# A change to a kernel

A Trainium2 kernel in Tile. Each change is traced through the code before it is run; then its result is given, and at the end why.

## The inputs

From the reference program:

~~~python
D_MODEL = 1024
BATCH = 1
SEQ = 512
DEPTH = 1
CONV_CH = 512
CONV_WIDTH = 31
N_HEADS = 8
N_KV_HEADS = 2
HEAD_DIM = 64
WINDOW = 128
ATTN_BLOCK = 128
N_GROUPS = 4
EXPERTS_PER_GROUP = 8
N_EXPERTS = N_GROUPS * EXPERTS_PER_GROUP
EXPERT_TOP_K = 2
D_FF_EXPERT = 512
MOE_BLOCK = 128
NORM_EPS = 1e-6
Q_DIM = N_HEADS * HEAD_DIM
KV_DIM = N_KV_HEADS * HEAD_DIM
IN_COLS = 2 * CONV_CH + Q_DIM + 2 * KV_DIM + 2 * D_MODEL
GDN_HEADS = 4
GDN_HEAD_DIM = 128
GDN_WIDTH = GDN_HEADS * GDN_HEAD_DIM
GDN_CONV = 4
GDN_CHUNK = 64
NSA_HEADS = 8
NSA_KV_GROUPS = 2
NSA_GROUP_HEADS = NSA_HEADS // NSA_KV_GROUPS
NSA_HEAD_DIM = 64
NSA_WIDTH = NSA_HEADS * NSA_HEAD_DIM
NSA_KV_WIDTH = NSA_KV_GROUPS * NSA_HEAD_DIM
CMP_BLOCK = 32
CMP_STRIDE = 16
CMP_HIDDEN = 128
SEL_BLOCK = 64
SEL_COUNT = 16
WINDOW_2 = 512
Q_BLOCK = 128
ROPE_THETA = 500000.0
ROPE_DIM = NSA_HEAD_DIM // 4
FORCED_SCORE = 1000.0
NEG_INF = -1e30
FFN_HIDDEN = -(-8 * D_MODEL // (3 * 256)) * 256
def setup_inputs(seed=0):
    out = dict(first_inputs(seed))
    for name, value in second_inputs(seed + 1).items():
        if name != "x":
            out[name + "_2"] = value
    return out
def setup_inputs(seed=0):
    import zlib
    import numpy as np
    out = dict(_drawn_inputs(seed))
    spreads = {}
    factors = {'g_mix': 3.058,
     'ln_conv_b': 3.007,
     'sinks': 4.038,
     'b_group': 8.911,
     'b_expert': 3.918,
     'mix_norm_gain_2': 4.753,
     'gdn_out_norm_gain_2': 7.884,
     'cmp_pos_k_2': 64.0,
     'cmp_pos_v_2': 64.0,
     'ffn_norm_gain_2': 13.988,
     'b_dw': 3.466}
    for name, (base, spread) in spreads.items():
        noise = np.random.default_rng([zlib.crc32(name.encode()), seed]).standard_normal(out[name].shape)
        drawn = base * np.exp(spread * noise) if base else spread * noise
        out[name] = jnp.asarray(drawn.astype(out[name].dtype))
    for name, factor in factors.items():
        out[name] = (out[name] * factor).astype(out[name].dtype)
    return out
~~~

## The kernel

This version passes the check below. Parts that the changes do not touch are left out, as marked.

~~~python
from collections import deque
import numpy as np
import concourse.bass as bass
import concourse.tile as tile
from concourse import mybir
F32 = mybir.dt.float32
F32R = mybir.dt.float32r
BF16 = mybir.dt.bfloat16
AF = mybir.ActivationFunctionType
ALU = mybir.AluOpType
AX = mybir.AxisListType
PSUM = bass.MemoryType.PSUM
P = 128
S = 512
D = 1024
NT = S // P
KD = D // P
EPS = 1e-6
NEG = -1e30
def _constants():
    c = {}
    k = np.arange(P)
    c["ident"] = np.eye(P)
    bias = np.zeros((P, 8, 256))
    q = k[:, None]
    j = np.arange(256)[None, :]
    rel = 128 + q - j
    ok = (rel >= 0) & (rel < 128)
    for h in range(8):
        slope = np.float32(2.0 ** (-(h + 1)))
        bias[:, h] = np.where(ok, -(slope * rel.astype(np.float32)), NEG)
    c["swa_bias"] = bias.reshape(P, 2048)
# ... lines 33 to 42 stand in the diff
    c["same"] = same
    c["gmask"] = np.where(c["cum"], 0.0, NEG)
    c["nmask"] = np.where(k[None, :] <= k[:, None], 0.0, NEG)
    lev = np.zeros((P, 6, P))
    for i in range(6):
        b = 1 << i
        hi, lo = k[None, :], k[:, None]
        lev[:, i] = (hi // (2 * b) == lo // (2 * b)) & (hi // b % 2 == 1) & (lo // b % 2 == 0)
    c["lev"] = lev.reshape(P, 768)
    e = np.zeros((P, 2, 2, 64))
# ... lines 53 to 55 left out
    c["dup"] = e.reshape(P, 256)
    rot = np.zeros((P, P))
    for g in range(2):
        for d in range(8):
            rot[g * 64 + 8 + d, g * 64 + d] = -1.0
            rot[g * 64 + d, g * 64 + 8 + d] = 1.0
    c["rot"] = rot
    t = np.arange(S)
    n = np.arange(32)
    vis = (16 * n[None, :] + 31 <= t[:, None]) & (n[None, :] < 31)
    c["cmask"] = np.where(vis, 0.0, NEG).reshape(NT, P, 32).transpose(1, 0, 2).reshape(P, 128)
    c["cvis"] = vis[:P]
    inv = np.float32(500000.0) ** (-np.arange(8, dtype=np.float32) / np.float32(8))
    ang = t.astype(np.float32)[None, :] * inv.astype(np.float32)[:, None]
    cos, sin = np.ones((2, 64, S), np.float32), np.zeros((2, 64, S), np.float32)
    for half in range(2):
        cos[:, half * 8:half * 8 + 8] = np.cos(ang)
        sin[:, half * 8:half * 8 + 8] = np.sin(ang)
    c["cos"] = cos.reshape(P, S)
    c["sin"] = sin.reshape(P, S)
# ... lines 76 to 82 stand in the diff
    _COFF[_n] = (_o, _CONST[_n].shape[1])
    _o += _CONST[_n].shape[1]
_NC = _o
_PV = {}
# ... lines 87 to 96 left out
def _layout(inputs):
    f = {n: np.asarray(a) for n, a in inputs.items()}
    out = {}
    out["x"] = f["x"].reshape(S, D)
    out["cst"] = np.concatenate([_CONST[n] for n in _CORDER], axis=1)
    def cols(a):
        return np.ascontiguousarray(a.reshape(-1, P).T)
    pv = {
        "w_dw": f["w_dw"][0, :, 0, :].reshape(31, 4, P).transpose(2, 1, 0).reshape(P, 124),
# ... lines 106 to 108 left out
        "gdn_conv_w": f["gdn_conv_w_2"][0].reshape(4, 12, P).transpose(2, 1, 0).reshape(P, 48),
        "out_norm_gain": cols(f["gdn_out_norm_gain_2"][0]),
        "pos_k": f["cmp_pos_k_2"][0].reshape(16, P).T,
        "pos_v": f["cmp_pos_v_2"][0].reshape(16, P).T,
    }
    out["pv"] = np.concatenate([pv[n] for n in _PV], axis=1)
    rv = {"sinks": f["sinks"][0], "router_b": np.concatenate([f["b_group"][0], f["b_expert"][0]]),
# ... lines 116 to 122 stand in the diff
    for n in ["w_in", "w_branch_gdn", "w_branch_nsa", "w_out", "w_gate_up", "w_down"]:
        out[n + "_2"] = f[n + "_2"][0]
    out["rows_a"] = np.concatenate([f["g_mix"][0], f["g_ffn"][0]])[None, :]
    out["rows_b"] = np.concatenate([f["g_final"], f["mix_norm_gain_2"][0]])[None, :]
    out["rows_c"] = np.concatenate([f["ffn_norm_gain_2"][0], f["final_norm_gain_2"]])[None, :]
    out["router"] = np.concatenate([f["w_group"][0], f["w_expert"][0]], axis=1).reshape(P, 8 * 36)
    for n in ["w_gate", "w_up", "w_down", "w_in", "w_conv_out", "w_attn_out", "w_out"]:
        out[n] = f[n][0]
    return {n: np.ascontiguousarray(a) for n, a in out.items()}
class Net:
    def __init__(self, tc, I, O, dbg=None):
        self.tc, self.nc, self.I, self.O = tc, tc.nc, I, O
# ... lines 135 to 145 left out
    def tap(self, name, ap):
        if name in self.dbg:
            self.nc.sync.dma_start(out=self.dbg[name], in_=ap)
    def ps(self):
        return self.psp.tile([P, 512], F32, tag="ps", name=self.nm("ps"))
    def ck(self, shape, dt=F32):
        return self.ckp.tile(shape, dt, tag="ck", name=self.nm("ck"))
    def small(self, shape, tag, dt=F32, bufs=None):
        return self.smp.tile(shape, dt, tag=tag, name=self.nm(tag), bufs=bufs)
# ... lines 155 to 169 left out
        for g, src in enumerate(srcs):
# ... lines 171 to 206 left out
    def after(self, n, fn):
        self.timers.append([n, fn])
# ... lines 209 to 227 left out
    def begin(self, n):
        ws = [self.next_w() for _ in range(n)]
        ps = [self.ps() for _ in range(n)]
        def half(i):
# ... lines 232 to 244 left out
    def halves(self, then):
        st = {}
        def first():
            st["w"], st["p"] = self.next_w(), self.ps()
            self.mm3(st["p"], *st["w"], self.xh, self.xl, KD, ks=range(KD // 2))
        def second():
            self.mm3(st["p"], *st["w"], self.xh, self.xl, KD, ks=range(KD // 2, KD))
            then(st["p"])
        return [first, second]
    def mm3(self, ps, wh, wl, xh, xl, K, cols=slice(None), ks=None):
        mm = self.nc.tensor.matmul
# ... lines 256 to 260 left out
    def hilo(self, src, h, l, scale=None, bias_engine=None):
# ... lines 262 to 275 left out
    def sumsq(self, x, scratch):
        ss = self.small([P, 1], "ss", bufs=4)
        self.nc.scalar.activation(out=scratch, in_=x, func=AF.Square, accum_out=ss)
        return ss
    def inv_rms(self, ss, width=D, r=None):
        v = self.small(list(ss.shape), "v%d" % ss.shape[-1], bufs=4)
        self.nc.vector.tensor_scalar(out=v, in0=ss, scalar1=1.0 / width, scalar2=EPS, op0=ALU.mult, op1=ALU.add)
        if r is None:
            r = self.small(list(ss.shape), "r%d" % ss.shape[-1], bufs=4)
        return self.rsqrt(v, r)
# ... lines 286 to 289 left out
    def turn(self, xs, t):
        for c in range(2):
            pt = self.ps()
# ... lines 293 to 322 left out
        cm = self.cp.tile([P, 160], F32, name="cmask")
# ... lines 324 to 331 left out
    def cst(self, n):
        o, w = _COFF[n]
        return self.I["cst"][:, o:o + w]
    def run(self):
        tc, nc, I = self.tc, self.nc, self.I
        from contextlib import ExitStack
        with ExitStack() as es:
            self.es = es
            self.cp = es.enter_context(tc.tile_pool(name="const", bufs=1))
            self.ckp = es.enter_context(tc.tile_pool(name="ck", bufs=19))
# ... lines 342 to 345 left out
            rows = I["rows_a"].rearrange("o (a d) -> o a d", a=2)
# ... lines 347 to 350 left out
            self.ones = self.cp.tile([P, P], F32, name="ones")
            nc.gpsimd.memset(self.ones, 1.0)
            self.eps = self.cp.tile([P, 1], F32, name="eps")
# ... lines 354 to 365 left out
    def more_loads(self):
        tc, nc, I = self.tc, self.nc, self.I
        rows = I["rows_a"].rearrange("o (a d) -> o a d", a=2)
# ... lines 369 to 393 left out
    def phase_a(self):
        nc, I = self.nc, self.I
# ... lines 396 to 408 left out
        for t2 in range(2):
            xs = self.ck([P, 2, D])
            ss = self.small([P, 2], "ss2")
# ... lines 412 to 430 left out
        for r_ in range(4):
            self.evac(q[:, r_], self.proj())
            if r_ == 0:
                pt = self.ps()
# ... lines 435 to 447 left out
        def tap(c, o):
            def go():
                if o == 0:
                    nc.vector.tensor_scalar(out=y[:, c], in0=v[:, c], scalar1=wdw[:, c, 30:31],
                                            scalar2=self.pv("b_dw")[:, c:c + 1], op0=ALU.mult, op1=ALU.add)
                else:
                    nc.vector.scalar_tensor_tensor(out=y[:, c, o:], in0=v[:, c, :512 - o], scalar=wdw[:, c, 30 - o:31 - o],
                                                   in1=y[:, c, o:], op0=ALU.mult, op1=ALU.add)
            return go
# ... lines 457 to 474 left out
        gates = {}
# ... lines 476 to 498 left out
        self.out_proj(Seg(mh), Seg(ml), done=self.tokens, then=self.logits)
# ... lines 500 to 509 left out
        nc, I = self.nc, self.I
        mm = nc.tensor.matmul
        kT = kv[:, 0]
        V = kv[:, 2].rearrange("p (t c) -> p t c", t=NT)
        bias = self.ck([P, 8, 256])
# ... lines 515 to 571 left out
    def conv_norm(self, y):
        nc = self.nc
        mm = nc.tensor.matmul
# ... lines 575 to 587 left out
        rs = self.small([P, 512], "sg", bufs=7)
# ... lines 589 to 592 left out
        for c in range(4):
            nc.vector.tensor_tensor(out=y[:, c], in0=y[:, c], in1=rs, op=ALU.mult)
            nc.scalar.activation(out=y[:, c], in_=y[:, c], func=AF.Silu, scale=self.pv("ln_conv_g")[:, c:c + 1],
                                 bias=self.pv("ln_conv_b")[:, c:c + 1])
# ... lines 597 to 600 left out
        nc, I = self.nc, self.I
# ... lines 602 to 626 left out
    def tokens(self, t):
# ... lines 628 to 633 left out
        nc.scalar.activation(out=k["xT"][:, t % 2].rearrange("p k q -> p (k q)"), in_=self.h[:, t], func=AF.Square,
                             accum_out=k["ss"][:, t % 2:t % 2 + 1])
        nc.vector.tensor_tensor(out=x.rearrange("p k q -> p q k"), in0=self.h[:, t].rearrange("p (q k) -> p q k", k=8),
                                in1=self.rows[:, 1].rearrange("p (q k) -> p q k", k=8), op=ALU.mult)
    def logits(self, t):
        nc = self.nc
        mm = nc.tensor.matmul
# ... lines 641 to 646 left out
        for c in range(2):
            pt = self.ps()
# ... lines 649 to 673 left out
        nc, I = self.nc, self.I
        mm = nc.tensor.matmul
        tt, ts_ = nc.vector.tensor_tensor, nc.vector.tensor_scalar
        U = self.route_c[:, 0:128]
        slots = self.route_c[:, 128:192]
# ... lines 679 to 702 left out
    def route(self, lg, U, slots, desc):
        nc = self.nc
        mm = nc.tensor.matmul
        tt, ts_ = nc.vector.tensor_tensor, nc.vector.tensor_scalar
# ... lines 707 to 720 left out
        tt(out=ge, in0=gl, in1=bc(gm, 4), op=ALU.subtract)
        nc.scalar.activation(out=ge, in_=ge, func=AF.Exp)
        pg = self.small([P, NT], "pg")
# ... lines 724 to 729 left out
        tt(out=el.rearrange("p t (g e) -> p t g e", g=4), in0=lg[:, :, 4:36].rearrange("p t (g e) -> p t g e", g=4),
           in1=pen[:, :, :, None].to_broadcast([P, NT, 4, 8]), op=ALU.add)
# ... lines 732 to 739 left out
        tt(out=e2, in0=m2, in1=m1, op=ALU.subtract)
# ... lines 741 to 744 left out
        tt(out=w1, in0=w1, in1=pg, op=ALU.mult)
        tt(out=e2, in0=e2, in1=w1, op=ALU.mult)
        M = self.small([P, NT, 32], "M")
        tt(out=M, in0=hot1, in1=hot2, op=ALU.add)
# ... lines 749 to 752 left out
        pr = self.ps()
# ... lines 754 to 756 left out
        tt(out=wt, in0=hot1, in1=bc(w1, 32), op=ALU.mult)
        tt(out=hot2, in0=hot2, in1=bc(e2, 32), op=ALU.mult)
        tt(out=wt, in0=wt, in1=hot2, op=ALU.add)
# ... lines 760 to 763 left out
        self.slots = slots
        pc = self.ps()
        tt(out=C[:, 0], in0=C[:, 3], in1=M[:, 3], op=ALU.add)
# ... lines 767 to 773 left out
    def overflow(self):
        nc, tc, I = self.nc, self.tc, self.I
        mm, tt = nc.tensor.matmul, nc.vector.tensor_tensor
        full = nc.values_load(self.full[0:1, 0:1], min_val=0, max_val=S)
        with tc.If(full > 64):
# ... lines 779 to 786 left out
            for t2 in range(2):
                x = ws[t2]
                tt(out=x, in0=self.xnh[t2].bitcast(F32), in1=self.xnl[t2].bitcast(F32), op=ALU.add)
                for k in range(KD):
                    pt = self.ps()
# ... lines 792 to 794 left out
            with tc.For_i(0, 32, 1) as e:
                hot = self.small([P, 32], "hot", bufs=1)
                nc.vector.tensor_scalar(out=hot, in0=self.route_c[:, 192:224], scalar1=left, scalar2=None, op0=ALU.is_equal)
                sel = self.small([P, NT, 32], "sel", bufs=1)
# ... lines 799 to 813 left out
                for half in range(2):
                    fs = slice(half * 512, half * 512 + 512)
# ... lines 816 to 823 left out
    def gather(self, qd, quad):
        nc = self.nc
        mm = nc.tensor.matmul
# ... lines 827 to 832 left out
        for k2 in range(4):
            pg = self.ps()
# ... lines 835 to 842 left out
    def gather_back(self, qd, quad):
# ... lines 844 to 847 left out
        for j in range(2):
# ... lines 849 to 852 left out
            pt = self.ps()
# ... lines 854 to 860 left out
        mm = nc.tensor.matmul
        ps = {}
# ... lines 863 to 877 left out
    def down(self, i, hm, q):
        nc = self.nc
        mm = nc.tensor.matmul
        pt = self.ps()
# ... lines 882 to 885 left out
        py = [self.ps() for _ in range(2)]
        for jj in range(2):
            w = [self.chunks.pop(("w_down", 2 * i + a, jj)) for a in range(2)]
            for j in range(2):
                for half in range(2):
                    for a in range(2):
                        ss = slice(a * 64, a * 64 + 64)
# ... lines 893 to 897 left out
        for half in range(2):
            fs = slice(half * 512, half * 512 + 512)
            self.hilo(py[half], q["yh"][:, i % 2, fs], q["yl"][:, i % 2, fs], scale=q["ws"][:, i % 2:i % 2 + 1])
    def combine(self, q, pairs, done=None):
        nc = self.nc
        mm = nc.tensor.matmul
        for t in range(NT):
            for half in range(2):
                fs = slice(half * 512, half * 512 + 512)
                pc = self.ps()
                for j in pairs:
                    l = q["ohT"][:, j, t * P:(t + 1) * P]
                    mm(pc, l, q["yh"][:, j, fs], start=j == pairs[0], stop=False)
                    mm(pc, l, q["yl"][:, j, fs], start=False, stop=j == pairs[-1])
                nc.vector.tensor_tensor(out=self.h[:, t, fs], in0=self.h[:, t, fs], in1=pc, op=ALU.add)
            if done:
                done(t)
    def s2(self, shape=(P, 512), dt=F32):
        return self.small(list(shape), "s2", dt, bufs=9)
    def start_b(self):
        nc, I = self.nc, self.I
        self.c = c = dict(self.c)
# ... lines 920 to 926 stand in the diff
        nc.scalar.activation(out=self.cp.tile([P, 1], F32, name="root"), in_=self.eps, func=AF.Sqrt)
        self.wi2 = I["w_in_2"].rearrange("(k p) f -> p k f", p=P)
        wi = self.wi2
        self.plan.append(self.misc_w)
# ... lines 931 to 938 left out
        gb, wb = self.cols(wi, 4384, KD), self.cols(Rows4(I["w_branch_nsa_2"]), 0, KD, 512, self.rows4)
        self.plan.extend(gb[:2])
        for f in range(KD):
# ... lines 942 to 950 stand in the diff
    def block2(self, q):
        nc = self.nc
        ts_ = nc.vector.tensor_scalar
        xs = [self.ck([P, 2, D]) for _ in range(2)]
        ss, v, r = ([self.cp.tile([P, 2, 2], F32, name=self.nm(n)) for _ in range(2)] for n in ("b_ss", "b_v", "b_r"))
        self.new_x()
        def stats(t):
            h, x, s = self.h[:, t], xs[t // 2][:, t % 2], ss[t // 2]
            nc.scalar.activation(out=x, in_=h, func=AF.Square, accum_out=s[:, 0, t % 2:t % 2 + 1])
            nc.vector.tensor_tensor(out=h, in0=h, in1=self.rows[:, 0], op=ALU.mult)
            nc.scalar.activation(out=x, in_=h, func=AF.Square, accum_out=s[:, 1, t % 2:t % 2 + 1])
        def pair(t2):
            s, v_, r_ = ss[t2], v[t2], r[t2]
            iv = self.small([P, 2], "iv")
            ts_(out=v_[:, 0], in0=s[:, 0], scalar1=1.0 / D, scalar2=EPS, op0=ALU.mult, op1=ALU.add)
            nc.vector.reciprocal(out=iv, in_=v_[:, 0])
            ts_(out=v_[:, 1], in0=s[:, 1], scalar1=1.0 / D, scalar2=None, op0=ALU.mult)
# ... lines 968 to 992 left out
        nc, I = self.nc, self.I
        self.in_b = True
        tt = nc.vector.tensor_tensor
# ... lines 996 to 1006 left out
        self.out_proj(Seg(mh), Seg(ml), done=self.ffn_x, then=self.ffn_t)
# ... lines 1008 to 1023 left out
    def misc(self):
        nc, I, c = self.nc, self.I, self.c
        mm, tt = nc.tensor.matmul, nc.vector.tensor_tensor
        ts_ = nc.vector.tensor_scalar
        keep = lambda n, w: self.cbp.tile([P, NT, w], F32, name=n)
        s = lambda n: self.small([P, NT, 4], n, bufs=1)
# ... lines 1030 to 1053 stand in the diff
            ea = self.small([P, 4], "ea", bufs=1)
            nc.scalar.activation(out=ea, in_=self.rv("a_log"), func=AF.Exp)
            nc.scalar.activation(out=g, in_=u, func=AF.Ln)
            ts_(out=az, in0=u, scalar1=-1.0, scalar2=None, op0=ALU.add)
            tt(out=e, in0=e, in1=az, op=ALU.subtract)
            nc.vector.reciprocal(out=u, in_=u)
            tt(out=e, in0=e, in1=u, op=ALU.mult)
            tt(out=g, in0=g, in1=e, op=ALU.add)
# ... lines 1062 to 1082 stand in the diff
            tt(out=self.be, in0=self.be, in1=self.beta, op=ALU.mult)
        self.after(2, one)
# ... lines 1085 to 1096 stand in the diff
            for h in range(4):
                ch = part * 4 + h
                p = self.proj()
                self.tick()
                y = dst[:, h]
                nc.scalar.activation(out=y, in_=p, func=AF.Copy, scale=cw[:, ch, 3:4])
                for o in range(1, 4):
                    nc.vector.scalar_tensor_tensor(out=y[:, o:], in0=p[:, :512 - o], scalar=cw[:, ch, 3 - o:4 - o],
                                                   in1=y[:, o:], op0=ALU.mult, op1=ALU.add)
                nc.scalar.activation(out=y, in_=y, func=AF.Silu)
# ... lines 1107 to 1126 stand in the diff
                    for i in range(2):
                        self.after(4 + h // 2, lambda i=i, h=h: scale(i, h))
        self.settle()
        self.tap("gk", self.qkv[1])
        self.tap("gq", self.qkv[0])
        self.tap("gv", self.qkv[2])
        self.cmp_in = []
        self.TT, self.nwT, self.qkT, self.AT, self.X = (self.ck([P, 4, 4, P]) for _ in range(5))
        self.glc = self.cbp.tile([P, 4, 8], F32, name="glc")
# ... lines 1136 to 1148 stand in the diff
        mm(b4(pg), c["ident"], c["gmask"][:, None, :].to_broadcast([P, NT, P]), start=False, stop=True, skip_group_check=True)
        dT = self.s2()
        for t in range(NT):
# ... lines 1152 to 1158 stand in the diff
        for t in range(NT):
            ts = slice(t * P, (t + 1) * P)
            mm(pa[:, ts], k[:, ts], kb[:, ts], start=True, stop=True, skip_group_check=True)
            mm(pq[:, ts], k[:, ts], q[:, ts], start=True, stop=True, skip_group_check=True)
        AT = self.AT[:, h].rearrange("p t m -> p (t m)")
        tt(out=AT, in0=pa, in1=dT, op=ALU.mult)
        tt(out=self.qkT[:, h], in0=b4(pq), in1=b4(dT), op=ALU.mult)
        tt(out=q, in0=q, in1=eg, op=ALU.mult)
        yield
        pk, pv = self.ps(), self.ps()
        for t in range(NT):
            ts = slice(t * P, (t + 1) * P)
# ... lines 1171 to 1173 left out
        tt(out=b4(kbe), in0=b4(pk), in1=col(self.be), op=ALU.mult)
        tt(out=b4(k), in0=b4(pk), in1=col(self.ekd), op=ALU.mult)
        tt(out=b4(v), in0=b4(pv), in1=col(self.beta), op=ALU.mult)
# ... lines 1177 to 1189 left out
        for i in range(1, 6):
# ... lines 1191 to 1200 left out
            half = lambda a, j: a.rearrange("p (g two b) -> p g two b", two=2, b=b)[:, :, j]
# ... lines 1202 to 1239 left out
    def gdn_scan(self):
        nc, c = self.nc, self.c
        mm, tt = nc.tensor.matmul, nc.vector.tensor_tensor
# ... lines 1243 to 1245 left out
        for t in range(NT):
# ... lines 1247 to 1249 left out
            for hf in range(2):
                cc = 2 * t + hf
                rows = slice(hf * 64, hf * 64 + 64)
# ... lines 1253 to 1269 left out
                if cc < 7:
# ... lines 1271 to 1273 left out
                    else:
                        for h in range(4):
                            hs = slice(h * P, (h + 1) * P)
# ... lines 1277 to 1280 left out
            ss = self.small([P, 4], "ss4")
            o = self.s2()
            for h in range(4):
                hs = slice(h * P, (h + 1) * P)
                nc.scalar.activation(out=o[:, hs], in_=po[:, hs], func=AF.Square, accum_out=ss[:, h:h + 1])
            rs = self.inv_rms(ss, 128)
            o = self.s2()
            tt(out=v3(o), in0=v3(po), in1=rs[:, :, None].to_broadcast([P, 4, P]), op=ALU.mult)
            def turn(o=o, ts=ts):
                pt = self.ps()
                for h in range(4):
                    hs = slice(h * P, (h + 1) * P)
                    nc.tensor.transpose(pt[:, hs], o[:, hs], self.ident)
# ... lines 1294 to 1300 stand in the diff
        def turn():
            pr = self.ps()
            nc.tensor.matmul(pr, c["rot"], raw, start=True, stop=True)
# ... lines 1304 to 1311 stand in the diff
        def start():
# ... lines 1313 to 1325 stand in the diff
                    self.evac(self.nc_[:, 1], p)
                    self.cmp_in.append("v")
                    return
                vT = self.s2()
                self.evac(vT, p)
                def turn():
                    pt = self.ps()
                    for t in range(NT):
                        nc.tensor.transpose(pt[:, t * P:(t + 1) * P], vT[:, t * P:(t + 1) * P], self.ident)
                    self.evac(self.nv[:, i - 1], pt.rearrange("p (t c) -> p t c", t=NT))
                self.after(2, turn)
            return self.halves(use)
# ... lines 1338 to 1343 left out
    def compress(self):
        nc, I, c = self.nc, self.I, self.c
        mm = nc.tensor.matmul
        dup = c["dup"].rearrange("p (g m) -> p g m", g=2)
# ... lines 1348 to 1351 left out
        for i, n in enumerate("kv"):
            while len(self.cmp_in) <= i:
                yield
            src = self.nc_[:, i]
            w1 = self.ck([P, 16, P])
            nc.sync.dma_start(out=w1, in_=I["cmp_w1_" + n])
            w2 = self.small([P, 64], "w2")
# ... lines 1359 to 1378 left out
            for g in range(2):
                if n == "k":
                    gs = slice(g * 64, g * 64 + 64)
# ... lines 1382 to 1388 left out
    def nsa(self):
        nc, c = self.nc, self.c
        mm, tt = nc.tensor.matmul, nc.vector.tensor_tensor
        self.obh, self.obl = self.ck([P, 4, 512], F32R), self.ck([P, 4, 512], F32R)
        gate = self.gates.rearrange("p t (g r c) -> p t g r c", g=2, r=4)
        cmask = c["cmask"].rearrange("p (t n) -> p t n", t=NT)
        po = {}
        def cmp_scores(qb):
            qs = slice(qb * P, (qb + 1) * P)
            ps = self.ps()
            pv = ps[:, :256].rearrange("p (r g n) -> p g r n", r=4, g=2)
            for r in range(4):
                mm(ps[:, r * 64:r * 64 + 64], self.nq[:, r, qs], self.KC.rearrange("p g n -> p (g n)"), start=True, stop=True,
                   skip_group_check=True)
# ... lines 1403 to 1417 left out
            tt(out=s8, in0=s8, in1=sm[:, :, None].to_broadcast([P, 8, 32]), op=ALU.mult)
            return sc
        def cmp_values(qb, sc):
            po[qb] = self.ps()
            for g in range(2):
                pt = self.ps()
                for r in range(4):
                    nc.tensor.transpose(pt[:32, r * P:(r + 1) * P], sc[:, g, r], self.ident)
                PT = self.s2()
                nc.scalar.activation(out=PT[:32], in_=pt[:32], func=AF.Copy)
                mm(po[qb][g * 64:g * 64 + 64], self.VC[:, g], PT[:32], start=True, stop=False, skip_group_check=True)
        def scores(qb, ty, r2):
            nk = (qb + 1) * P
            qs = slice(qb * P, (qb + 1) * P)
            Pt = self.ck([P, 4, 512])
            mx = self.small([P, 4], "mx")
            sm = self.small([P, 4], "sm")
# ... lines 1435 to 1441 stand in the diff
                nc.scalar.activation(out=Pt[:, i, :nk], in_=ps[:, :nk], func=AF.Exp, scale=0.125, bias=mx[:, i:i + 1],
                                     accum_out=sm[:, i:i + 1])
            nc.vector.reciprocal(out=sm, in_=sm)
            s2 = sm.rearrange("p (g r) -> p g r", g=2)
            tt(out=s2, in0=s2, in1=gate[:, qb, :, r2 * 2:r2 * 2 + 2, 1 + ty], op=ALU.mult)
            for i in range(4):
                nc.vector.tensor_scalar(out=Pt[:, i, :nk], in0=Pt[:, i, :nk], scalar1=sm[:, i:i + 1], scalar2=None, op0=ALU.mult)
            return Pt
        def values(qb, ty, r2, Pt):
            for b in range(qb + 1):
                pt = self.ps()
                for i in range(4):
                    nc.tensor.transpose(pt[:, i * P:(i + 1) * P], Pt[:, i, b * P:(b + 1) * P], self.ident)
                PT = self.s2()
                self.evac(PT, pt)
                for g in range(2):
                    gs = slice(g * 64, g * 64 + 64)
                    mm(po[qb][gs, r2 * 256:r2 * 256 + 256], self.nv[:, ty, b, gs], PT[:, g * 256:g * 256 + 256], start=False,
                       stop=ty == 1 and b == qb, skip_group_check=True)
            if ty == 1 and r2 == 1:
                qs = slice(qb * P, (qb + 1) * P)
# ... lines 1463 to 1476 left out
    def merge_a(self):
        nc, I = self.nc, self.I
        def tile_a(f):
# ... lines 1480 to 1485 left out
            def value():
                pb = self.branch(self.oah, self.oal)
# ... lines 1488 to 1490 left out
    def merge_b(self, mh, ml):
        nc, I = self.nc, self.I
        gates = {}
        def gate(f):
            pg = self.proj()
# ... lines 1496 to 1500 left out
        for f in range(KD):
# ... lines 1502 to 1508 left out
            pb = self.branch(self.obh, self.obl)
# ... lines 1510 to 1538 left out
        nc, I = self.nc, self.I
# ... lines 1540 to 1547 left out
    def ffn(self):
        nc, I = self.nc, self.I
        mm = nc.tensor.matmul
        hh, hl = [], []
        for f in range(22):
            if f % 4 == 0:
                if f < 20:
                    hh.append(self.ck([P, 4, 512], F32R))
                    hl.append(self.ck([P, 4, 512], F32R))
                else:
                    last = self.ck([P, 4, 512], F32R)
                    hh.append(last[:, 0:2])
                    hl.append(last[:, 2:4])
            pg = self.proj()
            sg = self.small([P, 512], "sf")
            nc.scalar.activation(out=sg, in_=pg, func=AF.Silu)
            pu = self.proj()
            nc.vector.tensor_tensor(out=sg, in0=pu, in1=sg, op=ALU.mult)
            self.hilo(sg, hh[f // 4][:, f % 4], hl[f // 4][:, f % 4])
        self.out_plan(I["w_down_2"])
        self.out_ahead(1)
        self.rows = self.ck([P, D])
        nc.sync.dma_start(out=self.rows, in_=I["rows_c"][:, D:].to_broadcast([P, D]))
        self.out_proj(Seg(hh), Seg(hl), done=self.final)
    def final(self, t):
        nc = self.nc
        r = self.inv_rms(self.sumsq(self.h[:, t], self.ck([P, D])))
        nc.vector.scalar_tensor_tensor(out=self.h[:, t], in0=self.h[:, t], scalar=r, in1=self.rows, op0=ALU.mult, op1=ALU.mult)
        nc.sync.dma_start(out=self.O["out"][t * P:(t + 1) * P], in_=self.h[:, t])
    def out_plan(self, w):
        nc = self.nc
        wv = w.rearrange("(k p) f -> p k f", p=P)
        K = wv.shape[1]
        def chunk(half, kc):
            n = min(4, K - kc)
            raw = self.ck([P, n, 512])
            nc.sync.dma_start(out=raw, in_=wv[:, kc:kc + n, half * 512:half * 512 + 512])
            wh, wl = self.ck([P, n, 512], F32R), self.ck([P, n, 512], F32R)
            for k in range(n):
                nc.scalar.activation(out=wh[:, k], in_=raw[:, k], func=AF.Copy)
                self.wsub(wl[:, k], raw[:, k], wh[:, k])
            return half, kc, n, wh, wl
        self.oplan = deque(lambda half=half, kc=kc: chunk(half, kc) for half in range(2) for kc in range(0, K, 4))
        self.oready = deque()
        self.oK = K
    def out_ahead(self, n):
        while self.oplan and len(self.oready) < n:
            self.oready.append(self.oplan.popleft()())
    def out_proj(self, ah, al, done=None, then=None):
        nc = self.nc
        mm = nc.tensor.matmul
        K = self.oK
        while self.oplan or self.oready:
            self.out_ahead(2)
            part = [self.oready.popleft()]
            half, kc = part[0][:2]
            fs = slice(half * 512, half * 512 + 512)
            if kc == 0:
                acc = [self.ps() for _ in range(NT)]
            def step(kc, k, wh, wl, t):
                kk = kc + k
                ts = slice(t * P, (t + 1) * P)
                mm(acc[t], ah[:, kk, ts], wh[:, k], start=kk == 0, stop=False)
                mm(acc[t], ah[:, kk, ts], wl[:, k], start=False, stop=False)
                mm(acc[t], al[:, kk, ts], wh[:, k], start=False, stop=kk == K - 1)
            if kc + part[0][2] < K and (half == 0 or len(self.oplan) + len(self.oready) > 1):
                _, kc, n, wh, wl = part[0]
                for k in range(n):
                    for t in range(NT):
                        step(kc, k, wh, wl, t)
                continue
            while self.oready and self.oready[0][0] == half:
                part.append(self.oready.popleft())
            for t in range(NT):
                for _, kc, n, wh, wl in part:
                    for k in range(n):
                        step(kc, k, wh, wl, t)
                nc.vector.tensor_tensor(out=self.h[:, t, fs], in0=self.h[:, t, fs], in1=acc[t], op=ALU.add)
                if half and done:
                    done(t)
                if half and then and t:
                    then(t - 1)
            if half and then:
                then(NT - 1)
class Rows4:
    def __init__(self, w):
        self.v = w.rearrange("(g r d) f -> g d r f", g=2, d=64)
        self.shape = (P, 4)
class Seg:
    def __init__(self, tiles):
        self.t = tiles
    def __getitem__(self, i):
        p, k = i[0], i[1]
        return self.t[k // 4][(p, k % 4) + tuple(i[2:])]
def program(tc, I, O, dbg=None):
    Net(tc, I, O, dbg).run()
# ... lines 1644 to 1654 left out
~~~

## The check

Each version is built for the chip and then run in the instruction-level simulator with its race detector on. The run must end, and the outputs must be finite and agree with the reference within bounds. A version can fail by a data race, a semaphore race, a deadlock, NaN or inf, wrong values, a read of memory that it has not written, or a refusal by the build. The simulator fills memory that was never written with NaN and refuses most reads of bytes that still belong to an earlier tile. Tile gives a tile its slot at its first write; tiles of one tag take their slots in the order in which the code first writes them, while other ready work may be reordered; a deadlock over slots is found when the kernel is built.

## Change 1, to the kernel above

~~~diff
--- before.py
+++ after.py
@@ -33,10 +33,12 @@
     c["before"] = (k[:, None] < k[None, :])
     c["slots"] = np.broadcast_to(np.arange(64), (P, 64))
     c["desc"] = np.broadcast_to(32 - np.arange(32), (P, 32))
-    c["ones4"] = np.broadcast_to(np.eye(4)[None], (P, 4, 4)).reshape(P, 16)
+    ones = np.zeros((P, 4, 36))
     sel = np.zeros((P, 4, P))
     for h in range(4):
-        sel[h, h] = 1.0
+        ones[:, h, h] = ones[:, h, 32 + h] = 1.0
+        sel[h, h] = sel[32 + h, h] = 1.0
+    c["ones4"] = ones.reshape(P, 144)
     c["sel4"] = sel.reshape(P, 512)
     same = (k[:, None] // 64) == (k[None, :] // 64)
     c["cum"] = same & (k[:, None] <= k[None, :])
@@ -76,7 +78,7 @@
     return {n: np.ascontiguousarray(a, dtype=np.float32) for n, a in c.items()}
 _CONST = _constants()
 _CORDER = ["ident", "before", "slots", "desc", "swa_bias",
-           "ones4", "sel4", "cum", "same", "lev", "dup", "rot", "gmask", "nmask", "cmask", "cvis", "cos", "sin"]
+           "sel4", "ones4", "cum", "same", "lev", "dup", "rot", "gmask", "nmask", "cmask", "cvis", "cos", "sin"]
 _COFF = {}
 _o = 0
 for _n in _CORDER:
@@ -116,7 +118,7 @@
           "a_log": f["gdn_a_log_2"][0], "dt_bias": f["gdn_dt_bias_2"][0]}
     out["rv"] = np.concatenate([rv[n] for n in _RV])[None, :]
     w2 = f["w_in_2"][0]
-    out["w_misc"] = np.concatenate([w2[:, 2048:2056], w2[:, 3336:3360]], axis=1).reshape(8, P, 32).transpose(1, 0, 2)
+    out["w_misc"] = np.concatenate([w2[:, 2048:2056], w2[:, 3336:3360], w2[:, 2048:2052]], axis=1).reshape(8, P, 36).transpose(1, 0, 2)
     for n in ["k", "v"]:
         out["cmp_w1_" + n] = f[f"cmp_w1_{n}_2"][0].reshape(16, P, P).transpose(1, 0, 2)
         out["cmp_w2_" + n] = f[f"cmp_w2_{n}_2"][0]
@@ -920,7 +922,7 @@
         n0, n1 = _COFF["ones4"][0], _COFF["rot"][0] + P
         cb = self.ck([P, n1 - n0])
         nc.sync.dma_start(out=cb, in_=I["cst"][:, n0:n1])
-        for n in ("ones4", "sel4", "cum", "same", "lev", "dup", "rot"):
+        for n in ("ones4", "cum", "same", "lev", "dup", "rot"):
             o, w = _COFF[n]
             c[n] = cb[:, o - n0:o - n0 + w]
         self.rows = self.rows_of("rows_b")
@@ -942,9 +944,9 @@
             self.plan.extend(gb[f + 2:f + 3] + [wb[f]])
     def misc_w(self):
         nc = self.nc
-        raw = self.ck([P, 8, 32])
+        raw = self.ck([P, 8, 36])
         nc.sync.dma_start(out=raw, in_=self.I["w_misc"])
-        w = self.ck([P, 2, 8, 32], F32R)
+        w = self.ck([P, 2, 8, 36], F32R)
         nc.scalar.activation(out=w[:, 0], in_=raw, func=AF.Copy)
         nc.vector.tensor_tensor(out=w[:, 1], in0=raw, in1=w[:, 0].bitcast(F32), op=ALU.subtract)
         return w[:, 0], w[:, 1]
@@ -1030,24 +1032,31 @@
         row = lambda n: self.rv(n)[:, None, :].to_broadcast([P, NT, 4])
         p = self.proj()
         mT = self.s2()
-        nc.vector.tensor_copy(out=mT[:32], in_=p[:32])
-        self.brow = self.cbp.tile([4, 512], F32, name="brow")
-        self.grow = self.cbp.tile([4, 512], F32, name="grow")
+        nc.vector.tensor_copy(out=mT[:36], in_=p[:36])
+        self.brow = self.cbp.tile([36, 512], F32R, name="brow")
+        self.grow = self.cbp.tile([36, 512], F32R, name="grow")
+        self.sel = self.cbp.tile([36, 4, P], F32R, name="sel")
+        sel = self.s2((36, 512))
+        nc.sync.dma_start(out=sel, in_=self.cst("sel4")[:36])
+        nc.gpsimd.tensor_copy(out=self.sel.rearrange("p h m -> p (h m)"), in_=sel)
         self.beta, self.gates = keep("beta", 4), keep("gates", 24)
         self.ngc, self.be, self.ekd = keep("ngc", 4), keep("be", 4), keep("ekd", 4)
-        mt = self.small([P, NT, 32], "mt", bufs=1)
+        mt = self.small([P, NT, 36], "mt", bufs=1)
+        gw = mt.rearrange("p t (a h) -> p t a h", a=9)
         z, az, e, u, g, gc, gl = (s(n) for n in ("z", "az", "e", "u", "g", "gc", "gl"))
         def one():
             pt = self.ps()
             for t in range(NT):
                 nc.tensor.transpose(pt[:, t * 32:t * 32 + 32], mT[:32, t * P:(t + 1) * P], self.ident[:32, :32])
-            nc.vector.tensor_copy(out=mt, in_=pt[:, :128].rearrange("p (t f) -> p t f", t=NT))
+            nc.vector.tensor_copy(out=mt[:, :, :32], in_=pt[:, :128].rearrange("p (t f) -> p t f", t=NT))
             tt(out=z, in0=mt[:, :, 4:8], in1=row("dt_bias"), op=ALU.add)
             ts_(out=az, in0=z, scalar1=-1.0, scalar2=None, op0=ALU.mult)
             tt(out=az, in0=az, in1=z, op=ALU.min)
-            for o, i in ((self.brow, mT[:4]), (self.beta, mt[:, :, 0:4]), (self.gates, mt[:, :, 8:32])):
+            for o, i in ((mT[:36], mT[:36]), (self.beta, mt[:, :, 0:4]), (self.gates, mt[:, :, 8:32])):
                 nc.scalar.activation(out=o, in_=i, func=AF.Tanh, scale=0.5)
                 ts_(out=o, in0=o, scalar1=0.5, scalar2=0.5, op0=ALU.mult, op1=ALU.add)
+            self.parts36(mT[:36], self.brow)
+            nc.gpsimd.memset(mt, 0.0)
         def two():
             nc.scalar.activation(out=e, in_=az, func=AF.Exp)
             ts_(out=u, in0=e, scalar1=1.0, scalar2=None, op0=ALU.add)
@@ -1062,21 +1071,20 @@
             ts_(out=z, in0=z, scalar1=0.0, scalar2=None, op0=ALU.max)
             tt(out=g, in0=g, in1=z, op=ALU.add)
             ts_(out=ea, in0=ea, scalar1=-1.0, scalar2=None, op0=ALU.mult)
-            tt(out=g, in0=g, in1=ea[:, None, :].to_broadcast([P, NT, 4]), op=ALU.mult)
-            self.tap("ld", g)
+            tt(out=gw[:, :, 0:9:8], in0=g[:, :, None].to_broadcast([P, NT, 2, 4]),
+               in1=ea[:, None, None, :].to_broadcast([P, NT, 2, 4]), op=ALU.mult)
         def three():
             pc = self.ps()
-            gf = g.rearrange("p t h -> p (t h)")
-            mm(pc[:, 0:16], c["cum"], gf, start=True, stop=True, skip_group_check=True)
-            mm(pc[:, 16:32], c["same"], gf, start=True, stop=True, skip_group_check=True)
+            v = lambda a: pc[:, a:a + 16].rearrange("p (t h) -> p t h", t=NT)
+            mm(v(0), c["cum"], gw[:, :, 0], start=True, stop=True, skip_group_check=True)
+            mm(v(16), c["same"], gw[:, :, 0], start=True, stop=True, skip_group_check=True)
             pr = self.ps()
             for t in range(NT):
-                mm(pr[:4, t * P:(t + 1) * P], g[:, t], c["cum"], start=True, stop=True, skip_group_check=True)
-            v = lambda a: pc[:, a:a + 16].rearrange("p (t h) -> p t h", t=NT)
+                mm(pr[:36, t * P:(t + 1) * P], gw[:, t].rearrange("p a h -> p (a h)"), c["cum"], start=True, stop=True, skip_group_check=True)
             nc.vector.tensor_copy(out=gc, in_=v(0))
             tt(out=gl, in0=v(16), in1=gc, op=ALU.subtract)
             ts_(out=self.ngc, in0=gc, scalar1=-1.0, scalar2=None, op0=ALU.mult)
-            nc.vector.tensor_copy(out=self.grow, in_=pr[:4])
+            self.parts36(pr[:36], self.grow)
         def four():
             nc.scalar.activation(out=self.ekd, in_=gl, func=AF.Exp)
             nc.scalar.activation(out=self.be, in_=gc, func=AF.Exp)
@@ -1085,12 +1093,14 @@
         self.after(4, two)
         self.after(6, three)
         self.after(14, four)
+    def parts36(self, src, out):
+        self.nc.scalar.activation(out=out, in_=src, func=AF.Copy)
+        self.nc.vector.tensor_tensor(out=out[32:36], in0=src[32:36], in1=out[32:36].bitcast(F32), op=ALU.subtract)
     def gdn_qkv(self):
         nc, c = self.nc, self.c
         mm = nc.tensor.matmul
         cw = self.pv("gdn_conv_w").rearrange("p (c j) -> p c j", c=12)
         self.qkv, sums = {}, []
-        sel = c["sel4"].rearrange("p (h m) -> p h m", h=4)
         for part in (0, 1, 2):
             dst = self.qkv[part] = self.ck([P, 4, 512])
             ns = self.ps() if part != 2 else None
@@ -1107,20 +1117,23 @@
                 if ns is not None:
                     sq = self.s2()
                     nc.gpsimd.tensor_tensor(out=sq, in0=y, in1=y, op=ALU.mult)
-                    self.after(2, lambda h=h, sq=sq, ns=ns: mm(ns[:4], c["ones4"][:, 4 * h:4 * h + 4], sq, start=h == 0, stop=h == 3))
+                    self.after(2, lambda h=h, sq=sq, ns=ns: mm(ns[:36], c["ones4"][:, 36 * h:36 * h + 36], sq, start=h == 0, stop=h == 3))
             if ns is not None:
                 sums.append(ns)
             if part == 1:
-                rs = [self.s2((4, 512)) for _ in range(2)]
+                rs = [self.s2((36, 512)) for _ in range(2)]
+                rr = [self.s2((36, 512), F32R) for _ in range(2)]
                 def roots():
                     for i in range(2):
-                        nc.scalar.activation(out=rs[i], in_=sums[i][:4], func=AF.Sqrt, bias=self.eps[:4])
+                        nc.scalar.activation(out=rs[i], in_=sums[i][:36], func=AF.Sqrt, bias=self.eps[:36])
                     for i in range(2):
                         nc.vector.reciprocal(out=rs[i], in_=rs[i])
                     nc.vector.tensor_scalar(out=rs[0], in0=rs[0], scalar1=128 ** -0.5, scalar2=None, op0=ALU.mult)
+                    for i in range(2):
+                        self.parts36(rs[i], rr[i])
                 def scale(i, h):
                     pb = self.ps()
-                    mm(pb, sel[:4, h], rs[i], start=True, stop=True)
+                    mm(pb, self.sel[:, h], rr[i], start=True, stop=True)
                     nc.vector.tensor_tensor(out=self.qkv[i][:, h], in0=self.qkv[i][:, h], in1=pb, op=ALU.mult)
                 self.after(2, roots)
                 for h in range(4):
@@ -1136,13 +1149,12 @@
     def gdn_prep(self, h):
         nc, c = self.nc, self.c
         mm, tt = nc.tensor.matmul, nc.vector.tensor_tensor
-        sel = c["sel4"].rearrange("p (h m) -> p h m", h=4)
         lev = c["lev"].rearrange("p (s m) -> p s m", s=6)
         q, k, v = (self.qkv[i][:, h] for i in range(3))
         b4 = lambda t: t.rearrange("p (t m) -> p t m", t=NT)
         col = lambda a: a[:, :, h:h + 1].to_broadcast([P, NT, P])
         pg = self.ps()
-        mm(pg, sel[:4, h], self.grow, start=True, stop=False, skip_group_check=True)
+        mm(pg, self.sel[:, h], self.grow, start=True, stop=False, skip_group_check=True)
         eg = self.s2()
         nc.scalar.activation(out=eg, in_=pg, func=AF.Exp)
         nc.vector.tensor_copy(out=self.glc[:, h], in_=eg.rearrange("p (c t) -> p c t", t=64)[:, :, 63])
@@ -1152,7 +1164,7 @@
             ts = slice(t * P, (t + 1) * P)
             nc.scalar.activation(out=dT[:, ts], in_=pg[:, ts], func=AF.Exp, bias=self.ngc[:, t, h:h + 1])
         pb = self.ps()
-        mm(pb, sel[:4, h], self.brow, start=True, stop=True)
+        mm(pb, self.sel[:, h], self.brow, start=True, stop=True)
         kb = self.s2()
         tt(out=kb, in0=k, in1=pb, op=ALU.mult)
         pa, pq = self.ps(), self.ps()
@@ -1294,7 +1306,7 @@
                 nc.scalar.activation(out=self.oT[:, :, ts], in_=v3(pt), func=AF.Copy, scale=self.og)
             self.after(2, turn)
             yield
-    def rope(self, p, out, cmp=False):
+    def rope(self, p, out, then=None):
         nc, c = self.nc, self.c
         raw = self.s2()
         nc.scalar.activation(out=raw, in_=p, func=AF.Copy)
@@ -1304,8 +1316,8 @@
             nc.vector.tensor_tensor(out=out, in0=pr, in1=self.cs[:, 1], op=ALU.mult)
             nc.gpsimd.tensor_tensor(out=raw, in0=raw, in1=self.cs[:, 0], op=ALU.mult)
             nc.vector.tensor_tensor(out=out, in0=out, in1=raw, op=ALU.add)
-            if cmp:
-                self.cmp_in.append("k")
+            if then:
+                then(out)
         self.after(2, turn)
     def nsa_proj(self):
         nc, I = self.nc, self.I
@@ -1313,13 +1325,29 @@
             self.cs = self.ck([P, 2, 512])
             nc.sync.dma_start(out=self.cs, in_=I["cst"][:, _COFF["cos"][0]:_COFF["cos"][0] + 1024].rearrange("p (a t) -> p a t", a=2))
             self.nc_ = self.ck([P, 2, 512])
-            self.nk = self.ck([P, 4, 512])
-            self.nv = self.nk[:, 2:4].rearrange("p a (t c) -> p a t c", t=NT)
+            self.qhl = [self.ck([P, 4, 512], F32R) for _ in range(2)]
+            self.khh = [self.ck([P, 2, 512], F32R) for _ in range(2)]
+            self.kl = self.ck([P, 2, 512], F32R)
+            self.nv = self.ck([P, 2, 512]).rearrange("p a (t c) -> p a t c", t=NT)
             self.nq = self.ck([P, 4, 512])
+        half = [slice(0, 64), slice(64, 128)]
         def query(r):
-            return self.halves(lambda p: self.rope(p, self.nq[:, r]))
+            def then(src):
+                for g, t in enumerate(self.qhl):
+                    gs, other = half[g], half[1 - g]
+                    nc.scalar.activation(out=t[gs, r], in_=src[gs], func=AF.Copy)
+                    nc.vector.tensor_tensor(out=t[other, r], in0=src[gs], in1=t[gs, r].bitcast(F32), op=ALU.subtract)
+            return self.halves(lambda p: self.rope(p, self.nq[:, r], then))
         def key(i):
-            return self.halves(lambda p: self.rope(p, self.nc_[:, 0] if i == 0 else self.nk[:, i - 1], i == 0))
+            if i == 0:
+                return self.halves(lambda p: self.rope(p, self.nc_[:, 0], lambda _: self.cmp_in.append("k")))
+            def then(src):
+                for g, t in enumerate(self.khh):
+                    for s in half:
+                        nc.scalar.activation(out=t[s, i - 1], in_=src[half[g]], func=AF.Copy)
+                    nc.vector.tensor_tensor(out=self.kl[half[g], i - 1], in0=src[half[g]], in1=t[half[g], i - 1].bitcast(F32),
+                                            op=ALU.subtract)
+            return self.halves(lambda p: self.rope(p, self.s2(), then))
         def value(i):
             def use(p):
                 if i == 0:
@@ -1435,7 +1463,9 @@
             for i in range(4):
                 gs = slice(i // 2 * 64, i // 2 * 64 + 64)
                 ps = self.ps()
-                mm(ps[:, :nk], self.nq[gs, r2 * 2 + i % 2, qs], self.nk[gs, ty, :nk], start=True, stop=False, skip_group_check=True)
+                q, n = self.qhl[i // 2][:, r2 * 2 + i % 2, qs], max(nk, 256)
+                mm(ps[:, :n], q, self.khh[i // 2][:, ty, :n], start=True, stop=False, skip_group_check=True)
+                mm(ps[:, :n], q[gs], self.kl[gs, ty, :n], start=False, stop=False, skip_group_check=True)
                 mm(ps[:, nk - P:nk], c["ident"], c["nmask"], start=False, stop=True, skip_group_check=True)
                 nc.vector.tensor_reduce(out=mx[:, i:i + 1], in_=ps[:, :nk], axis=AX.X, op=ALU.max)
                 nc.vector.tensor_scalar(out=mx[:, i:i + 1], in0=mx[:, i:i + 1], scalar1=-0.125, scalar2=None, op0=ALU.mult)
~~~

### Trace

1. Hunks in order.
- Constants: `ones4` becomes [P,144] (4×36, ones at h and 32+h); `sel4` gains row 32+h; `_CORDER` puts `sel4` before `ones4`.
- `w_misc` widens to 36 columns (beta logits repeated at 32..35); `misc_w` tiles [P,8,36] and [P,2,8,36], tag "ck".
- `start_b`: `sel4` leaves `cb`.
- `misc`: `mT[:36]`; `brow`, `grow`, `sel` become F32R with 36 partitions in `cbp`; one more "s2" tile; `mt` is [P,4,36] with view `gw`; memset of `mt`; `parts36`.
- `two`/`three`: g goes into `gw[:, :, 0:9:8]`; the matmuls read `gw`; `pr[:36]`.
- `gdn_qkv`: `ns[:36]`, `rs` 36 rows, two more "s2" tiles `rr`, `self.sel`.
- `gdn_prep`: `self.sel` replaces `sel[:4]`.
- `rope`: callback `then`.
- `nsa_proj`: `nk` is replaced by `qhl`×2, `khh`×2, `kl`, `nv` (tag "ck"); key rope output goes to an "s2" tile.
- `scores`: two F32R matmuls, n = max(nk,256).

2. Constants. `cb` spans ones4..rot: 144+128+128+768+256+128 = 1552 columns, 6208 B, under the 8 KiB of a [P,4,512] ck tile. `sel4` lies before n0 and is read through `self.cst("sel4")[:36]`; both printed readers of `c["sel4"]` are removed. The DMA is fp32 to fp32 on sync, and the F32R rounding is a GpSimd SBUF copy, so no PSUM and no DMA cast is involved.

3. Is `p[:36]` written? The weight from `misc_w` has 36 columns, so the matmul output has 36 partitions if `proj` sizes its output from the weight. The body of `proj` is left out, so whether 32 is fixed there cannot be settled.

4. `one`. Transposes read `mT[:32]` before the in-place Tanh on `mT[:36]`; Tile orders that write after the reads. `z`, `beta`, `gates` read `mt` columns 4:8, 0:4, 8:32, all within the copied `:32`. Columns 32..35 are unwritten until `memset(mt, 0.0)`, which is traced after those reads and before `two`. Rows 4..31 of `mT` become sigmoids of finite logits, and `sel` is zero there, so they add 0×finite.

5. `parts36`. The Copy writes all 36 rows as hi = round(src); then `out[32:36] = src − hi`. Both inputs start at partition 32, a quadrant start, and for `pr` only one input is PSUM. `sel[:,h]` sums row h (hi) and row 32+h (lo). Rows h and 32+h hold the same source value: duplicated weight columns for `brow`, a=0 and a=8 for `grow`, duplicated ones for `ns`. The sum restores the value.

6. `two`/`three`. `gw[:, :, 0:9:8]` selects a=0,8, columns 0..3 and 32..35, with three free dims [4,2,4]. `gw[:, :, 0]` is a [P,4,4] moving operand, and `v(0)`, `v(16)` are disjoint columns of single-matmul groups. `gw[:, t]` as stationary has 36 columns, the middle 28 zero, so `pr` rows 4..31 are 0. For t=0..3 columns 0..511 of `pr[:36]` are all written before `parts36`.

7. `roots`. Rows 4..31 of `ns` are 0; sqrt(1e-6)=1e-3, reciprocal 1000, finite, then multiplied by zero. `eps[:36]` lies in a [P,1] tile. `ns[:36]` spans quadrants 0 and 1, both cleared by `start=h == 0`, and the tile has its own bank.

8. "s2" pressure (bufs=9). At `roots`: rs×2 and rr×2 are live, plus up to two pending `sq`. `rs` is released after `parts36`; `rr` after the scales at ticks 4 and 5. `mT` ends in `one`, `sel` after its copy. That is about six, with no cycle. In the NSA rope a key needs `raw` and `out` together, one more than before; the interleaving is left out.

9. Query split. g=0: `t[0:64,r]` = hi of src[0:64]; `t[64:128,r]` = src[0:64] − hi. Both inputs start at partition 0 and the output at 64. g=1: inputs at 64, output at 0. The Trainium skill, "VectorE: DVE Perf Modes", has the back end compare the start partitions of the SBUF inputs; these match. It also describes engine channels counted from an instruction's start partition. On a 64-partition shift between input and output for VectorE or ScalarE the skill does not say. This remains the open legality question, and the printed old code shows no such shift.

10. Key split. `khh[g][:, i-1]` receives hi of group g in both halves; one of the two Copies shifts by 64 partitions on ScalarE. `kl[half[g]]` = src − hi, with all operands on the same half. i=1,2 fill ty=0,1; `kl` has both halves written after g=0,1. Rope writes all 512 columns, so `:n` at n=256 for qb=0 (nk=128) reads written data.

11. Scores. First matmul, K=128: hi·khi + lo·khi. Second: `q[gs]` is the hi half for g (hi sits at `gs`), times `kl[gs]`. The sum is q·k less lo·lo. For qb=0, n=256; qb=1, 256; qb=3, 512, one bank. Columns nk..n are written and never read. `start=True` sets the bits on `:n`, so the second matmul and the mask at `nk-P:nk` accumulate.

12. Bank conflict? The second matmul is a K=64 tile, at row 0 for i=0,1 and row 64 for i=2,3, writing the same bank as its full-array neighbours. The Trainium skill, "PSUM — Partial Sum Buffer", reports a collision for different row tiles of one tiling mode. The neighbours in this bank are K=128 matmuls that occupy every row group, a different mode. The two K=64 tiles of i=1 and i=2 go to separate `ps()` tiles and have full matmuls between them. The F32R outputs start at partition 0 with M=128. The condition of the rule is not met.

13. "ck" pressure (bufs=19). `start` grows from 4 tiles (cs, nc_, nk, nq) to 9 (cs, nc_, qhl×2, khh×2, kl, nv, nq). Visible live set: `cb`, `rows`, xh/xl (2 to 4), qkv 3, TT/nwT/qkT/AT/X 5, NSA 9, giving 21 to 23 before streamed weights if all overlapped. The old count on the same basis is 16 to 18 plus raw/hi/lo weights, already at or above 19, so that full overlap cannot be the real schedule. Slots come at first write, so `qhl`, `khh`, `kl`, `nv` claim theirs only as their projections finish, while AT, X and qkv parts retire. The order of these against `gdn_scan` is left out. In `nsa`: nq, qhl×2, khh×2, kl, nv, obh, obl, Pt×2, x, oah/oal make about 17 before weights. The margin is thin and cannot be closed from the printed lines.

14. Space. `cbp` gains 2 KiB per partition for `sel`; `mt` gains 64 B. The total cannot be formed.

15. Weighing. No printed line shows a certain fault. Values close in steps 5 to 7 and 11, and first writes in steps 4 and 10. The possible failures are a build refusal of the shifted operands or space, and a slot deadlock on "ck". The riskiest new access is the unwritten `mt[:, :, 32:36]` and the middle columns read through `gw[:, t]`, closed by `nc.gpsimd.memset(mt, 0.0)`. The forecast is a pass, with the five extra ck tiles as the main residual risk.

Verdict before the run: it passes the check (chance of passing: 55 in 100).

### Result

The version deadlocked.

~~~text
DeadlockException: Deadlock detected!
Tile ck_1190_7196 (needed by I-7197, InstDMACopy from kernel.py::1385) is waiting for a slot of tag 'ck' of pool 'ck' (bufs=19); all of that tag's slots are held by ck_1042_6411, ck_1141_6922, ck_1145_6927, ck_1146_6928, ck_1147_6929, ck_1185_7169, ck_1186_7171, ck_1187_7173, ck_879_5381, ck_889_5395, ck_890_5396, ck_891_5397, ck_892_5398, ck_934_5677, ck_949_5827, ck_971_5998, ck_990_6173, ck_991_6174, ck_992_6175.
If the tiles on a line above must be live at the same time, raise bufs= for their tag or give some of them another tag.
  line 1681, in kernel: with tile.TileContext(nc) as tc:
~~~

## Trying a fix

Step 13 foresaw this: `start` asks for nine ck tiles where four stood, and `ck_1190_7196`, the `w1` of `compress` (I-7197), finds all 19 slots held. Packing half-filled tiles and dropping `nq`, whose values `qhl` already holds, returns four slots and keeps the split.

~~~diff
--- before.py
+++ after.py
@@ -1323,12 +1323,13 @@
         nc, I = self.nc, self.I
         def start():
-            self.cs = self.ck([P, 2, 512])
+            cn = self.ck([P, 4, 512])
+            self.cs, self.nc_ = cn[:, 0:2], cn[:, 2:4]
             nc.sync.dma_start(out=self.cs, in_=I["cst"][:, _COFF["cos"][0]:_COFF["cos"][0] + 1024].rearrange("p (a t) -> p a t", a=2))
-            self.nc_ = self.ck([P, 2, 512])
             self.qhl = [self.ck([P, 4, 512], F32R) for _ in range(2)]
-            self.khh = [self.ck([P, 2, 512], F32R) for _ in range(2)]
-            self.kl = self.ck([P, 2, 512], F32R)
-            self.nv = self.ck([P, 2, 512]).rearrange("p a (t c) -> p a t c", t=NT)
-            self.nq = self.ck([P, 4, 512])
+            kh = self.ck([P, 4, 512], F32R)
+            self.khh = [kh[:, 0:2], kh[:, 2:4]]
+            kv = self.ck([P, 4, 512])
+            self.kl = kv[:, 0:2].bitcast(F32R)
+            self.nv = kv[:, 2:4].rearrange("p a (t c) -> p a t c", t=NT)
         half = [slice(0, 64), slice(64, 128)]
         def query(r):
@@ -1338,5 +1339,5 @@
                     nc.scalar.activation(out=t[gs, r], in_=src[gs], func=AF.Copy)
                     nc.vector.tensor_tensor(out=t[other, r], in0=src[gs], in1=t[gs, r].bitcast(F32), op=ALU.subtract)
-            return self.halves(lambda p: self.rope(p, self.nq[:, r], then))
+            return self.halves(lambda p: self.rope(p, self.s2(), then))
         def key(i):
             if i == 0:
@@ -1426,7 +1427,12 @@
             ps = self.ps()
             pv = ps[:, :256].rearrange("p (r g n) -> p g r n", r=4, g=2)
+            for g in range(2):
+                gs, other = slice(g * 64, g * 64 + 64), slice(64 - g * 64, 128 - g * 64)
+                nc.scalar.activation(out=self.KC[other, g], in_=self.KC[gs, g], func=AF.Copy)
             for r in range(4):
-                mm(ps[:, r * 64:r * 64 + 64], self.nq[:, r, qs], self.KC.rearrange("p g n -> p (g n)"), start=True, stop=True,
-                   skip_group_check=True)
+                for g in range(2):
+                    a = r * 64 + g * 32
+                    mm(ps[:, a:a + 32], self.qhl[g][:, r, qs].bitcast(F32), self.KC[:, g], start=True, stop=True,
+                       skip_group_check=True)
             sc = self.s2((P, 2, 4, 32))
             s8 = sc.rearrange("p g r n -> p (g r) n")
~~~

The NSA set falls from nine ck slots to five, one above the old four, so `w1` should find a slot. The product of both halves of `qhl` with `KC` copied to both halves gives the old scores. Risks: the remaining extra slots during `nsa`, one more s2 tile per query, a left-out reader of `nq`, and an F32R view beside F32 data in one tile. The 64-partition shifts also remain untested. Chance of passing: 50 in 100.

The patched version was refused by the build.

~~~text
DOES NOT COMPILE: [INTERNAL_ERROR] [NCC_INLA001] Unhandled exception with message: === BIR verification failed ===
Reason: Instruction output is consumed by FP32r matmult I-7795 but is not rounded to FP32r
Instruction: I-7212
Opcode: TensorCopy
Instruction Source: (TensorCopy: I-7212)Source Kernel "kernel:"File "kernel.py",line 277
Output index: 0
Argument AP:
Access Pattern: [[2048,128],[1,512]]
Offset: 1024
Memory Location: {ck_1145_6927}@SB<0,114688>(128x8192)#Internal DebugInfo: <ck_1145_6927||[128, 4, 512]>
[cut]
~~~

### A second try, on top of the first

The run shows that the first fault is gone: slots were found for every ck tile, and the build reached verification. The patch fell short in one packing. Tile `ck_1145_6927`, [128, 4, 512], is `kv`; I-7212 is the TensorCopy at line 277, offset 1024, which is where `nv` begins, so likely the `evac` of the transposed values. FP32r matmult I-7795 likely reads `kl`, columns 0 to 1023 of the same tile, and the verifier asks rounding of every writer of that memory location, though the bytes differ. Rounding `nv` would harm the values, and a separate tile would cost a ck slot. A repair has to keep F32R readers off `kv`: `kl` becomes F32, and its single product in `scores` takes both operands as F32. The main product with `khh` stays F32R.

~~~diff
--- before.py
+++ after.py
@@ -1330,5 +1330,5 @@
             self.khh = [kh[:, 0:2], kh[:, 2:4]]
             kv = self.ck([P, 4, 512])
-            self.kl = kv[:, 0:2].bitcast(F32R)
+            self.kl = kv[:, 0:2]
             self.nv = kv[:, 2:4].rearrange("p a (t c) -> p a t c", t=NT)
         half = [slice(0, 64), slice(64, 128)]
@@ -1472,5 +1472,5 @@
                 q, n = self.qhl[i // 2][:, r2 * 2 + i % 2, qs], max(nk, 256)
                 mm(ps[:, :n], q, self.khh[i // 2][:, ty, :n], start=True, stop=False, skip_group_check=True)
-                mm(ps[:, :n], q[gs], self.kl[gs, ty, :n], start=False, stop=False, skip_group_check=True)
+                mm(ps[:, :n], q[gs].bitcast(F32), self.kl[gs, ty, :n], start=False, stop=False, skip_group_check=True)
                 mm(ps[:, nk - P:nk], c["ident"], c["nmask"], start=False, stop=True, skip_group_check=True)
                 nc.vector.tensor_reduce(out=mx[:, i:i + 1], in_=ps[:, :nk], axis=AX.X, op=ALU.max)
~~~

No F32R matmul reads `kv` any more, so the unrounded writer of `nv` is allowed. Tiles and their lifetimes stay as in the version that got past slot placement, so no deadlock is expected. The low product now keeps the unrounded remainder and is at least as exact; the group already mixes F32R with the BF16 mask product. What remains is a further refusal that this one hid, such as the 64-partition shifts, or wrong values. Chance of passing: 77 in 100.

The patched version passed the check.

The run confirms that the build accepts the tiles and that the outputs agree; it was not run on a chip. The patch cures both faults and gives up F32R only for the `kl` product. A separate `kl` tile would keep it for a sixth slot. Copying `KC` into its other half assumes zeros there, a guess at left-out lines. No hunk was tested alone.

## Why change 1 failed

By the check's description, a tile takes its slot of the shared tag at its first write, in code order; it holds the slot until its last use. Before the change, `start` asked for four ck tiles, few enough for `bufs=19`. The change made them nine.

The second fault came from the first try's packing. By the build's message, the output of an instruction whose data an FP32r matmult consumes must be rounded to FP32r. The refusal named a writer at another offset of the shared tile, so the test likely goes by tile and not by byte. On that reading, a tile that an F32R matmul reads may hold no F32 data that an engine copied there unrounded, in any part.

On a chip. The build stops while the instructions are being ordered, so no program exists and nothing reaches a chip.

The trace in hindsight. Step 13 counted 4 to 9 tiles correctly and got "21 to 23" live against 19. It then set the count aside: "so that full overlap cannot be the real schedule". That follows from the old kernel's pass, but it does not show that five more tiles fit beside an old count already at or above 19. The step also let the new tiles claim slots "while AT, X and qkv parts retire" without a line showing it, although the new tiles are last read in `nsa`. Neither count names `w1` of `compress`, the tile that waited. Step 15 should have ranked this above a pass. The patched version keeps the 64-partition shifts questioned in steps 9 and 10, and neither the build nor the check objected. It also leaves the code of steps 2 to 7 alone, so the pass bears those steps out as far as the check tests them. Half-filled tiles could have been noticed in the diff: `cs`, `nc_`, both `khh`, `kl` and `nv` each fill 4 KiB of the 8 KiB that step 2 gives a [P,4,512] ck tile.

To carry over. When a change adds long-lived tiles under a shared tag with fixed `bufs`, for example by splitting one tile into several, add the extra tiles to the live count between their first write and last read. If the count with streamed tiles then passes `bufs` and those tiles must be live at the same time, forecast a slot deadlock at build. Half-filled tiles can be packed to win slots back, but unrounded F32 data should not share a tile with an operand that an F32R matmul reads.
